# A change to a kernel

A Trainium2 kernel in Tile for eight cores. Each change is traced through the code before it is run; then its result is given, and at the end why.

## The inputs

From the reference program:

~~~python
D_MODEL = 1024
BATCH = 1
SEQ = 1024
DEPTH = 2
D_PLE = 256
N_MIXERS = 2
GDN_HEADS = 8
GDN_DK = 128
GDN_DV = 128
GDN_CONV = 4
GDN_CHUNK = 64
GDN_QK = GDN_HEADS * GDN_DK
GDN_V = GDN_HEADS * GDN_DV
GDN_IN = 2 * GDN_QK + 2 * GDN_V + 2 * GDN_HEADS
FOX_HEADS = 16
FOX_DH = 64
FOX_BLOCK = 128
FOX_W = FOX_HEADS * FOX_DH
FOX_IN = 4 * FOX_W + FOX_HEADS
N_GDN = (DEPTH + 1) // 2
N_FOX = DEPTH // 2
DN_ALPHA = (2 * DEPTH) ** 0.25
DN_BETA = (8 * DEPTH) ** -0.25
LN_EPS = 1e-5
RMS_EPS = 1e-6
kernel_name = 'hybrid_gdn_fox_deepnorm_ple'
F32 = jnp.float32
_drawn_inputs = setup_float32
def setup_float32(seed: int = 0) -> dict:
    key = jax.random.key(0)
    ks = jax.random.split(key, 20)
    nrm = jax.random.normal
    x = nrm(ks[0], (BATCH, SEQ, D_MODEL), F32)
    p = nrm(ks[1], (DEPTH, BATCH, SEQ, D_PLE), F32)
    ln_g = 1.0 + 0.02 * nrm(ks[2], (DEPTH, D_MODEL), F32)
    ln_b = 0.02 * nrm(ks[3], (DEPTH, D_MODEL), F32)
    ple_w_gate = nrm(ks[4], (DEPTH, D_MODEL, D_MODEL), F32) * D_MODEL ** -0.5
    ple_w_proj = nrm(ks[5], (DEPTH, D_PLE, D_MODEL), F32) * D_PLE ** -0.5
    gdn_w_in = nrm(ks[6], (N_GDN, D_MODEL, GDN_IN), F32) * D_MODEL ** -0.5
    gdn_conv_w = nrm(ks[7], (N_GDN, GDN_CONV, 2 * GDN_QK + GDN_V), F32) * GDN_CONV ** -0.5
    gdn_a_log = jnp.log(jax.random.uniform(ks[8], (N_GDN, GDN_HEADS), F32, 1.0, 16.0))
    dt = jnp.exp(jax.random.uniform(ks[9], (N_GDN, GDN_HEADS), F32, np.log(1e-3), np.log(1e-1)))
    gdn_dt_bias = dt + jnp.log(-jnp.expm1(-dt))
    gdn_norm_g = 1.0 + 0.02 * nrm(ks[10], (N_GDN, GDN_DV), F32)
    gdn_w_out = nrm(ks[11], (N_GDN, GDN_V, D_MODEL), F32) * (GDN_V ** -0.5) * DN_BETA
    fox_w_in = nrm(ks[12], (N_FOX, D_MODEL, FOX_IN), F32) * D_MODEL ** -0.5
    fox_b_f = jax.random.uniform(ks[13], (N_FOX, FOX_HEADS), F32, 1.0, 5.0)
    fox_q_norm_g = 1.0 + 0.02 * nrm(ks[14], (N_FOX, FOX_DH), F32)
    fox_k_norm_g = 1.0 + 0.02 * nrm(ks[15], (N_FOX, FOX_DH), F32)
    fox_w_out = nrm(ks[16], (N_FOX, FOX_W, D_MODEL), F32) * (FOX_W ** -0.5) * DN_BETA
    return {'x': x, 'p': p, 'ln_g': ln_g, 'ln_b': ln_b, 'ple_w_gate': ple_w_gate,
            'ple_w_proj': ple_w_proj, 'gdn_w_in': gdn_w_in, 'gdn_conv_w': gdn_conv_w,
            'gdn_a_log': gdn_a_log, 'gdn_dt_bias': gdn_dt_bias, 'gdn_norm_g': gdn_norm_g,
            'gdn_w_out': gdn_w_out, 'fox_w_in': fox_w_in, 'fox_b_f': fox_b_f,
            'fox_q_norm_g': fox_q_norm_g, 'fox_k_norm_g': fox_k_norm_g, 'fox_w_out': fox_w_out}
def setup_float32(seed=0):
    import zlib
    import numpy as np
    out = dict(_drawn_inputs(seed))
    spreads = {}
    factors = {'gdn_norm_g': 8.0, 'fox_q_norm_g': 8.0, 'fox_k_norm_g': 8.0}
    for name, (base, spread) in spreads.items():
        noise = np.random.default_rng([zlib.crc32(name.encode()), seed]).standard_normal(out[name].shape)
        drawn = base * np.exp(spread * noise) if base else spread * noise
        out[name] = __import__('jax').numpy.asarray(drawn.astype(out[name].dtype))
    for name, factor in factors.items():
        out[name] = (out[name] * factor).astype(out[name].dtype)
    return out
def setup_inputs():
    return {k: jnp.asarray(v).astype(jnp.bfloat16) for k, v in setup_float32(0).items()}
~~~

## The kernel

This version passes the check below. Parts that the changes do not touch are left out, as marked.

~~~python
import numpy as np
import ml_dtypes
from concourse import mybir
import concourse.bass as bass
from concourse.replica_groups import get_cc_xor_peer_info
BF = mybir.dt.bfloat16
F32 = mybir.dt.float32
AF = mybir.ActivationFunctionType
OP = mybir.AluOpType
AX = mybir.AxisListType
ALPHA = 4.0 ** 0.25
BIG = 1e30
# ... lines 13 to 37 left out
        for cc in range(8):
# ... lines 39 to 46 left out
def kernel(tc, ins, outs):
    nc = tc.nc
    V, A, P, T, SY = nc.vector, nc.scalar, nc.gpsimd, nc.tensor, nc.sync
# ... lines 50 to 65 left out
    with tc.sbuf_pool(name="main", bufs=1) as mp:
        cb = mp.tile([128, NCB, 128], BF, name="cb")
        ch = mp.tile([128, 8, 64], BF, name="ch")
        cf = mp.tile([128, 2, 128], F32, name="cf")
        ident = cb[:, 0, :]
        triu, ones = cf[:, 0, :], cf[:, 1, :]
        xown = mp.tile([128, 1024], BF, name="xown")
        oT = mp.tile([128, 8, 128], BF, name="oT")
        oR = mp.tile([128, 8, 128], BF, name="oR")
# ... lines 75 to 86 stand in the diff
        x2 = mp.tile([128, 1024], BF, name="x2")
        x2T = mp.tile([128, 8, 128], BF, name="x2T")
        mhalf = mp.tile([128, 16], F32, name="mhalf")
        P.memset(mhalf[:], -0.5)
        mtmp = mp.tile([128, 1], F32, name="mtmp")
        epst = mp.tile([128, 2], F32, name="epst")
        P.memset(epst[:, 0:1], 1e-6)
        P.memset(epst[:, 1:2], 1e-5)
        def rsqa(dst, src, e, scale=1.0):
            A.activation(dst, src, AF.Sqrt, scale=scale, bias=epst[:, e:e + 1])
            V.reciprocal(dst, dst)
        def rsq(dst, src, eps, scale=1.0):
# ... lines 99 to 104 stand in the diff
            xn = wout
            xT = gp.tile([128, 8, 1024], BF, name="xT")
            wz = gp.tile([128, 8, 128], BF, name="wz")
# ... lines 108 to 115 left out
            ngf = gp.tile([128, 1], F32, name="ngf")
            wz0 = gp.tile([128, 256], BF, name="wz0")
            wproj = gp.tile([128, 4, 1024], BF, name="wproj")
# ... lines 119 to 140 left out
            SY.dma_start(out=ch[:].rearrange("p a b -> p (a b)"), in_=ch_d[:, :])
            ldw(2)
            SY.dma_start(out=wz[:], in_=gwv[:, :, bass.ds(pid * 128 + 3072, 128)])
            SY.dma_start(out=ngc[:], in_=ins["gdn_norm_g"].rearrange("o d -> d o"))
            for l in range(2):
                SY.dma_start(out=pown[:, l, :], in_=ins["p"][l, 0][bass.ds(pid * 128, 128), :])
                for k in range(2):
                    SY.dma_start(out=wproj[:, 2 * l + k, :], in_=ins["ple_w_proj"][l][k * 128:(k + 1) * 128, :])
            SY.dma_start(out=xown[:], in_=x[bass.ds(pid * 128, 128), :])
# ... lines 150 to 157 stand in the diff
            for g in range(3):
                V.memset(hT[:, g, 0:3], 0.0)
            qkv = [gp.tile([128, 8, 128], BF, name=n) for n in ("qs", "ks", "vs")]
            ba = gp.tile([128, 8, 2], F32, name="ba")
            A.activation(mtmp[:], mhalf[:, 0:1], AF.Exp)
            def warm0(n, tag):
                w_ = PA(tag, [128, 256])
                for _ in range(n):
                    T.matmul(w_[:], lhsT=wz0[:, 0:128], rhs=wz0[:], start=True, stop=True)
# ... lines 167 to 169 left out
            def xpose(b):
                tp = PA(("x", "r")[b % 2], [128, 8, 128], BF)
# ... lines 172 to 178 left out
            def proj_in(g, b0, nb, tag="pj", after=None):
                n = nb * 128
                hp = PA(tag, [128, n])
                for k in range(8):
                    T.matmul(hp[:], lhsT=wqkv[:, g, k, :], rhs=xT[:, k, b0 * 128:b0 * 128 + n], start=k == 0, stop=k == 7)
                dst = hT[:, g, 3 + b0 * 128:3 + b0 * 128 + n]
                if g == 0:
                    A.copy(dst, hp[:])
                elif after is not None:
                    with tc.issue_after(after):
# ... lines 189 to 195 stand in the diff
                    t0 = (h * 4 + b) * 128
                    for j in range(4):
                        T.matmul(cp[:, b, :], lhsT=hT[:, g, t0 + j:t0 + j + 128], rhs=dg[:, g * 4 + j, :], start=j == 0, stop=j == 3)
                dst = qkv[g][:, h * 4:h * 4 + 4, :]
                if g == 1:
                    with tc.issue_after(ln_i.ins):
                        A.activation(thk[:, h, :], cp[:].rearrange("p a b -> p (a b)"), AF.Tanh, scale=0.5)
                    with tc.issue_after(gs_i.ins):
                        V.scalar_tensor_tensor(out=dst.rearrange("p a b -> p (a b)"), in0=thk[:, h, :], scalar=1.0,
                                               in1=cp[:].rearrange("p a b -> p (a b)"), op0=OP.add, op1=OP.mult)
# ... lines 206 to 212 left out
            tp = PA("t", [128, 12], BF)
# ... lines 214 to 247 left out
            eGd = gp.tile([128, 8], F32, name="eGd")
            beG = gp.tile([128, 8], F32, name="beG")
            glast = gp.tile([128, 8], F32, name="glast")
# ... lines 251 to 257 stand in the diff
            V.tensor_scalar(out=yy[:, :, 1:2], in0=ba[:, :, 1:2], scalar1=dtb[:], scalar2=None, op0=OP.add)
            ay_i = V.scalar_tensor_tensor(out=ay[:], in0=yy[:], scalar=-1.0, in1=yy[:], op0=OP.mult, op1=OP.max)
            proj_in(1, 6, 2, after=ay_i.ins)
            A.activation(nea[:], alog[:], AF.Exp)
            A.activation(ay[:], ay[:], AF.Exp, scale=-1.0)
            ln_i = A.activation(ay[:], ay[:], AF.Ln, bias=1.0)
            V.scalar_tensor_tensor(out=yy[:], in0=yy[:], scalar=0.0, in1=ay[:], op0=OP.max, op1=OP.add)
            V.tensor_scalar(out=go[:].unsqueeze(2), in0=yy[:, :, 1:2], scalar1=nea[:], scalar2=-1.0, op0=OP.mult, op1=OP.mult)
            V.tensor_scalar(out=lbt[:].unsqueeze(2), in0=yy[:, :, 0:1], scalar1=-1.0, scalar2=None, op0=OP.mult)
            gps = PA("t", [128, 2, 8])
# ... lines 268 to 288 left out
            def decay(which):
                mi = (2, 1)[which]
                for h in range(2):
# ... lines 292 to 295 left out
                    for b in range(4):
# ... lines 297 to 299 left out
                        else:
                            last = A.activation(DT[:, c, :], gr[:, b, :], AF.Exp, bias=nGc[:, c:c + 1])
                return last if which else None
            decay(0)
            last_exp = decay(1)
# ... lines 305 to 315 left out
            szg = gp.tile([128, 8, 128], BF, name="szg")
            V.tensor_copy(ngf[:], ngc[:])
            pk = []
            def sumsq(h):
                c0 = h * 4
                cs = slice(c0, c0 + 4)
# ... lines 322 to 325 left out
            def prep(h):
                c0 = h * 4
                cs = slice(c0, c0 + 4)
# ... lines 329 to 334 left out
                kk = PA(("x", "r")[h], [128, 4, 128])
# ... lines 336 to 340 left out
            def prep_q(h):
                c0 = h * 4
                cs = slice(c0, c0 + 4)
# ... lines 344 to 368 left out
            def invert(g, lev):
                s = 1 << lev
                c0 = g * 4
                cs = slice(c0, c0 + 4)
                xp = PA("x", [128, 4, 64])
# ... lines 374 to 382 left out
                if lev < 6:
                    X = Xs[lev - 1]
# ... lines 385 to 392 left out
                if lev < 6:
                    tp = PA("t", [128, 4, 64])
# ... lines 395 to 403 left out
            def mats(g):
                c0 = g * 2
                cs = slice(c0, c0 + 2)
                zp = PA("x", [128, 2, 256])
# ... lines 408 to 416 left out
            oss = gp.tile([128, 8], F32, name="oss")
            ob = gp.tile([128, 8, 128], BF, name="ob")
            osq = gp.tile([128, 2, 128], BF, name="osq")
            def chain(c):
                sp = PA("t", [128, 128])
# ... lines 422 to 424 left out
                if c == 0:
                    V.tensor_copy(Sb[1][:], sp[:])
                else:
                    V.scalar_tensor_tensor(out=Sb[c + 1][:], in0=Sb[c][:], scalar=eG[:, c, 0:1], in1=sp[:], op0=OP.mult, op1=OP.add)
            def outs_(cl, tag, tag2):
                n = len(cl)
                op_ = PA(tag, [128, n, 128])
                for b, c in enumerate(cl):
                    T.matmul(op_[:, b, :], lhsT=kda[:, c, 1, :], rhs=uw[:, c, 0, :], start=True, stop=c == 0)
                    if c > 0:
                        T.matmul(op_[:, b, :], lhsT=AQ[:, c, 1, :], rhs=Sb[c][:], start=False, stop=True)
# ... lines 436 to 448 stand in the diff
            lb_i = prep(1)
            for lev in range(7):
# ... lines 451 to 462 left out
            with tc.issue_after(lb_i.ins):
                for c in range(8):
                    V.tensor_scalar(out=dgl[:, c, :], in0=ident, scalar1=eG[:, c, 1:2], scalar2=None, op0=OP.mult)
# ... lines 466 to 469 left out
            mats(2)
            chain(4)
# ... lines 472 to 491 stand in the diff
                    T.transpose(tp[:, 2 * l + k, :], pown[:, l, k * 128:(k + 1) * 128], ident)
            A.copy(pT[:], tp[:])
# ... lines 494 to 512 stand in the diff
            SY.dma_start(out=wgate[:, k, :], in_=ins["ple_w_gate"][0][k * 128:(k + 1) * 128, :])
        fwd = ins["fox_w_in"][0].rearrange("(k p) c -> p k c", p=128)
        for k in range(8):
            SY.dma_start(out=fwqk[:, k, 0:2048], in_=fwd[:, k, 0:2048])
        SY.dma_start(out=fwqk[:, :, 2048:2064], in_=fwd[:, :, 4096:4112])
        for k in range(8):
            SY.dma_start(out=fwv[:, k, :], in_=fwd[:, k, 2048:3072])
        with tc.collective(replica_groups=GROUPS, shared_outs=[oR[:]], sems=1) as cc:
# ... lines 521 to 568 stand in the diff
            gc = fp.tile([128, 2], BF, name="gc")
            gcol = fp.tile([128, 1], F32, name="gcol")
# ... lines 571 to 595 stand in the diff
                    SY.dma_start(out=gc[hh * 64:(hh + 1) * 64, 1:2], in_=ins["fox_k_norm_g"].rearrange("o d -> d o"))
# ... lines 597 to 608 stand in the diff
                vr = fp.tile([128, 8, 130], BF, name="vrecv")
                zsnd = fp.tile([128, 8, 128], BF, name="zsnd")
                zr = fp.tile([128, 8, 128], BF, name="zr")
                qkT = fp.tile([128, 8, 2, 128], BF, name="qkT")
                P.memset(vs_[:], 1.0)
                def proj(w, c0, n):
                    p_ = PB("pj", [128, n])
                    for k in range(8):
                        T.matmul(p_[:], lhsT=x2T[:, k, :], rhs=w[:, k, c0:c0 + n], start=k == 0, stop=k == 7)
                    return p_
                fy = fp.tile([128, 16], F32, name="fy")
                fa = fp.tile([128, 16], F32, name="fa")
                lfs = fp.tile([128, 8, 2], F32, name="lfs")
                fss = fp.tile([128, 2, 16], F32, name="fss")
                fsq = fp.tile([128, 2, 16, 64], BF, name="fsq")
                fn = fp.tile([128, 2, 16, 64], BF, name="fn")
                lf = fp.tile([128, 2, 8], F32, name="lf")
                pre = fp.tile([128, 2, 8], F32, name="pre")
                nch = fp.tile([128, 16], F32, name="nch")
                auxk = fp.tile([128, 16, 68], BF, name="auxk")
                auxq = fp.tile([128, 16, 68], BF, name="auxq")
                P.memset(pre[:], 0.0)
                for a_ in (auxk, auxq):
# ... lines 632 to 644 stand in the diff
                        for j in range(4):
                            T.transpose(tp[:, j, :], fn[:, qk, hf * 8 + 2 * j:hf * 8 + 2 * j + 2, :].rearrange("p a b -> p (a b)"), ident)
                        if qk == 0:
                            V.tensor_scalar(out=qkT[:, hf * 4:hf * 4 + 4, qk, :], in0=tp[:], scalar1=gcol[:], scalar2=None, op0=OP.mult)
                        else:
                            A.copy(qkT[:, hf * 4:hf * 4 + 4, qk, :], tp[:])
                with tc.collective(replica_groups=GROUPS, shared_outs=[lfr[:], QK[0:64], vr[:], zr[:]], sems=4) as cc:
                    r0, r1, r2, r3 = cc.sems
                    fps = proj(fwqk, 2048, 16)
                    V.tensor_tensor(out=fy[:], in0=fps[:], in1=bfb[:], op=OP.add)
                    A.activation(fa[:], fy[:], AF.Abs)
                    A.activation(fa[:], fa[:], AF.Exp, scale=-1.0)
# ... lines 657 to 673 stand in the diff
                    for h in range(2):
# ... lines 675 to 693 stand in the diff
                        else:
                            V.tensor_copy(vs_[:].rearrange("p j (a d) -> p j a d", a=2)[:, 4:8, :, 0:64], p4)
                    i2 = cc.remote_dma_broadcast_einops(vr[:], vs_[:], remote_sem=r2, rearrange="R P S F -> S P R F")
                    cc.wait_inc(r2, i2, acquire=[vr[:]])
                    for hf in range(2):
                        p_ = proj(fwz, hf * 512, 512)
                        zt = fp.tile([128, 512], F32, name=f"zt{hf}")
                        A.activation(zt[:], p_[:], AF.Tanh, scale=0.5)
                        with tc.issue_after(cc_i.ins):
                            V.tensor_scalar(out=zt[:], in0=zt[:], scalar1=0.5, scalar2=0.5, op0=OP.mult, op1=OP.add)
# ... lines 704 to 715 stand in the diff
            mneg = fp.tile([128, 16, 2], F32, name="mneg")
            ob2 = fp.tile([128, 8, 128], BF, name="ob2")
            units = [[(0, 7)], [(1, 7)], [(0, 6), (0, 0)], [(1, 6), (1, 0)], [(0, 5), (0, 1)], [(1, 5), (1, 1)],
                     [(0, 4), (0, 2)], [(1, 4), (1, 2)], [(0, 3), (1, 3)]]
            with tc.sbuf_pool(name="att", bufs=6) as ap, tc.psum_pool(name="psC", bufs=1, reuse_waits="tile") as pc:
                def PC(tag, shape, bufs, dt=F32):
                    return pc.tile(shape, dt, tag=tag, name="pc_" + tag, bufs=bufs)
                def pass1(u):
# ... lines 724 to 730 stand in the diff
                                runs[-1][4] += 1
                            else:
                                runs.append([h, tb, sb, i, 1])
                        for h, tb, s0, i0, m in runs:
                            last = s0 + m == tb + 1
                            T.matmul(sp[:, i0:i0 + m, :], lhsT=QK[:, h, tb, 0, :], rhs=QK[:, h, s0:s0 + m, 1, :], start=True, stop=not last)
                            if last:
                                T.matmul(sp[:, i0 + m - 1, :], lhsT=ident, rhs=cb[:, 3, :], start=False, stop=True)
                        for h, tb, s0, i0, m in runs:
                            hb = h * 8 + tb
                            src = sp[:, i0:i0 + m, :].rearrange("p a b -> p (a b)")
                            if tb >= 4:
                                V.tensor_reduce(out=mneg[:, hb, s0 // 4:s0 // 4 + 1], in_=src, axis=AX.X, op=OP.max, negate=True)
                                if s0:
# ... lines 745 to 751 stand in the diff
                        A.copy(QK[64:68, h, tb, 0, :], tq[64:68, i, :])
                def pass2(u):
                    flat = [(i, h, tb, sb) for i, (h, tb) in enumerate(units[u]) for sb in range(tb + 1)]
                    po = PC("po", [128, 2, 65], 2)
                    pts = []
                    for bk in range(2):
                        sp = PC("s2", [128, 4, 128], 2)
                        for j, (i, h, tb, sb) in enumerate(flat[bk * 4:bk * 4 + 4]):
                            T.matmul(sp[:, j, :], lhsT=QK[:, h, sb, 1, :], rhs=QK[:, h, tb, 0, :], start=True, stop=sb != tb)
                            if sb == tb:
                                T.matmul(sp[:, j, :], lhsT=ident, rhs=cb[:, 1, :], start=False, stop=True)
                        pt = ap.tile([128, 4, 128], BF, name="pt")
                        A.activation(pt[:], sp[:], AF.Exp)
                        pts.append(pt)
                    for n, (i, h, tb, sb) in enumerate(flat):
                        T.matmul(po[:, i, :], lhsT=pts[n // 4][:, n % 4, :], rhs=vr[:, sb, h * 65:h * 65 + 65], start=sb == 0, stop=sb == tb)
                    m = len(units[u])
# ... lines 769 to 810 stand in the diff
                        if r:
                            to = get_cc_xor_peer_info(arm.logical, r)
                            for hf in range(2):
                                cc.remote_dma(og[:, r, hs[hf]], x3[:, hs[hf]], remote_sem=cc.sems[hf], pid=to.peer_pid,
                                              routing_id=to.peer_routing_id, dma_engine_mask=to.peer_dma_mask)
                        else:
                            cc.wait_entry_barrier(synchronizes=[og[:]])
                            inc = sum(bin(get_cc_xor_peer_info(arm.logical + q, q).peer_dma_mask).count("1") for q in range(1, 8))
                            for hf in range(2):
                                cc.wait_inc(cc.sems[hf], inc, acquire=[og[:, :, hs[hf]]])
# ... lines 821 to 823 left out
~~~

## The check

Each version is built for the chip and then run in the instruction-level simulator with its race detector on. The run must end, and the outputs must be finite and agree with the reference within bounds. A version can fail by a data race, a semaphore race, a deadlock, NaN or inf, wrong values, a read of memory that it has not written, or a refusal by the build. The simulator fills memory that was never written with NaN and refuses most reads of bytes that still belong to an earlier tile. Tile gives a tile its slot at its first write; tiles of one tag take their slots in the order in which the code first writes them, while other ready work may be reordered; a deadlock over slots is found when the kernel is built.

## Change 1, to the kernel above

~~~diff
--- before.py
+++ after.py
@@ -75,12 +75,13 @@
         wout = mp.tile([128, 8, 1024], BF, name="wout")
         wgate = mp.tile([128, 8, 1024], BF, name="wgate")
         fwqk = mp.tile([128, 8, 2064], BF, name="fwqk")
-        lng = mp.tile([128, 1024], BF, name="lng")
-        lnb = mp.tile([128, 1024], BF, name="lnb")
+        lng = mp.tile([128, 2, 1024], BF, name="lng")
+        lnb = mp.tile([128, 2, 1024], BF, name="lnb")
+        gbb = mp.tile([128, 32], BF, name="gbb")
+        uwr = mp.tile([2, 1024], BF, name="uwr")
         gbr = mp.tile([32, 128], BF, name="gbr")
         gbc = mp.tile([128, 32], F32, name="gbc")
-        ppj = mp.tile([128, 1024], BF, name="ppj")
-        ppjT = mp.tile([128, 8, 128], BF, name="ppjT")
+        ppj = mp.tile([128, 2, 1024], BF, name="ppj")
         fwv = mp.tile([128, 8, 1024], BF, name="fwv")
         pown = mp.tile([128, 2, 256], BF, name="pown")
         pT = mp.tile([128, 4, 128], BF, name="pT")
@@ -99,6 +100,13 @@
             n = src.shape[1]
             V.tensor_scalar(out=dst, in0=src, scalar1=scale, scalar2=eps, op0=OP.mult, op1=OP.add)
             return P.tensor_tensor(out=dst, in0=dst, in1=mhalf[:, 0:n], op=OP.pow)
+        def ln_rows(l, pst):
+            gv = gbb[:].rearrange("p (l a k) -> p l a k", l=2, a=2)
+            for hf in range(2):
+                up = pst([2, 512])
+                for k in range(8):
+                    T.matmul(up[:], lhsT=gv[:, l, :, k], rhs=wgate[:, k, hf * 512:(hf + 1) * 512], start=k == 0, stop=k == 7)
+                A.copy(uwr[:, hf * 512:(hf + 1) * 512], up[:])
         with tc.sbuf_pool(name="gdn", bufs=1) as gp, tc.psum_pool(name="psA", bufs=2) as pa:
             def PA(tag, shape, dt=F32):
                 return pa.tile(shape, dt, tag=tag, name="pa_" + tag, bufs=2)
@@ -150,8 +158,9 @@
             for l in range(2):
                 SY.dma_start(out=gbr[l * 16:l * 16 + 8, :], in_=ins["ln_g"][l].rearrange("(k p) -> k p", p=128))
                 SY.dma_start(out=gbr[l * 16 + 8:l * 16 + 16, :], in_=ins["ln_b"][l].rearrange("(k p) -> k p", p=128))
-            SY.dma_start(out=lng[:], in_=ins["ln_g"][1].partition_broadcast(128))
-            SY.dma_start(out=lnb[:], in_=ins["ln_b"][1].partition_broadcast(128))
+            for l in range(2):
+                SY.dma_start(out=lng[:, l, :], in_=ins["ln_g"][l].partition_broadcast(128))
+                SY.dma_start(out=lnb[:, l, :], in_=ins["ln_b"][l].partition_broadcast(128))
             dg = gp.tile([128, 12, 128], BF, name="dg")
             cwT = gp.tile([128, 12], F32, name="cwT")
             hT = gp.tile([128, 3, 1028], BF, name="hT")
@@ -189,7 +198,8 @@
                         V.tensor_copy(dst, hp[:])
                 else:
                     V.tensor_copy(dst, hp[:])
-            thk = gp.tile([128, 2, 512], F32, name="thk")
+            DT = gp.tile([128, 8, 128], F32, name="DT")
+            thk = DT[:].rearrange("p c n -> p (c n)").rearrange("p (h n) -> p h n", h=2)
             def conv(g, h, tag="pj"):
                 cp = PA(tag, [128, 4, 128])
                 for b in range(4):
@@ -251,7 +261,6 @@
             Gs = gp.tile([128, 3, 8], BF, name="Gs")
             Gr = gp.tile([128, 8], F32, name="Gr")
             G24 = gp.tile([24, 128], BF, name="G24")
-            DT = gp.tile([128, 8, 128], F32, name="DT")
             DN = gp.tile([128, 8, 128], F32, name="DN")
             dgl = gp.tile([128, 8, 128], BF, name="dgl")
             V.tensor_scalar(out=yy[:, :, 0:1], in0=ba[:, :, 0:1], scalar1=-1.0, scalar2=None, op0=OP.mult)
@@ -436,13 +445,13 @@
                 cs = slice(cl[0], cl[0] + n)
                 for b, c in enumerate(cl):
                     A.activation(osq[:, b, :], op_[:, b, :], AF.Square, accum_out=oss[:, c:c + 1])
-                rsqa(oss[:, cs], oss[:, cs], 0, 1.0 / 128)
+                rsq(oss[:, cs], oss[:, cs], 1e-6, 1.0 / 128)
                 for b, c in enumerate(cl):
                     V.scalar_tensor_tensor(out=ob[:, c, :], in0=op_[:, b, :], scalar=oss[:, c:c + 1], in1=szg[:, c, :], op0=OP.mult, op1=OP.mult)
                 tp = PA(tag2, [128, n, 128], BF)
                 for b, c in enumerate(cl):
-                    T.transpose(tp[:, b, :], ob[:, c, :], ident)
-                V.tensor_scalar(out=oT[:, cs, :], in0=tp[:], scalar1=ngf[:], scalar2=None, op0=OP.mult)
+                    ti = T.transpose(tp[:, b, :], ob[:, c, :], ident)
+                return ti, V.tensor_scalar(out=oT[:, cs, :], in0=tp[:], scalar1=ngf[:], scalar2=None, op0=OP.mult)
             sumsq(0)
             sumsq(1)
             prep(0)
@@ -472,20 +481,6 @@
             chain(5)
             mats(3)
             chain(6)
-            for h in range(2):
-                zp = PA("pj", [128, 4, 128])
-                for b in range(4):
-                    for k in range(8):
-                        T.matmul(zp[:, b, :], lhsT=xT[:, k, (h * 4 + b) * 128:(h * 4 + b + 1) * 128], rhs=wz[:, k, :], start=k == 0, stop=k == 7)
-                with tc.issue_after(last_exp.ins):
-                    sz = A.activation(szg[:, h * 4:h * 4 + 4, :], zp[:], AF.Silu)
-            with tc.issue_after(sz.ins):
-                A.activation(mtmp[:], epst[:, 0:1], AF.Sqrt)
-            outs_([0, 1], "x", "t")
-            outs_([2, 3], "r", "x")
-            outs_([4, 5], "r", "t")
-            outs_([6], "x", "r")
-            outs_([7], "r", "t")
             tp = PA("pj", [128, 4, 128], BF)
             for l in range(2):
                 for k in range(2):
@@ -494,19 +489,29 @@
             tp = PA("pj", [128, 32], BF)
             T.transpose(tp[:], gbr[:], ident[0:32, 0:32])
             V.tensor_copy(gbc[:], tp[:])
-            for hf in range(2):
-                pj = PA("pj", [128, 4, 128])
-                for m in range(4):
+            V.tensor_copy(gbb[:], tp[:])
+            for h in range(2):
+                zp = PA("pj", [128, 4, 128])
+                for b in range(4):
+                    for k in range(8):
+                        T.matmul(zp[:, b, :], lhsT=xT[:, k, (h * 4 + b) * 128:(h * 4 + b + 1) * 128], rhs=wz[:, k, :], start=k == 0, stop=k == 7)
+                with tc.issue_after(last_exp.ins):
+                    sz = A.activation(szg[:, h * 4:h * 4 + 4, :], zp[:], AF.Silu)
+            for l in range(2):
+                for hf in range(2):
+                    pj = PA("pj", [128, 512])
                     for k in range(2):
-                        T.matmul(pj[:, m, :], lhsT=wproj[:, k, (hf * 4 + m) * 128:(hf * 4 + m + 1) * 128], rhs=pT[:, k, :], start=k == 0, stop=k == 1)
-                A.activation(ppjT[:, hf * 4:hf * 4 + 4, :], pj[:], AF.Copy, scale=0.5)
-            for hf in range(2):
-                pj = PA("pj", [128, 512])
-                for k in range(2):
-                    T.matmul(pj[:], lhsT=pT[:, 2 + k, :], rhs=wproj[:, 2 + k, hf * 512:(hf + 1) * 512], start=k == 0, stop=k == 1)
-                A.activation(ppj[:, hf * 512:(hf + 1) * 512], pj[:], AF.Copy, scale=0.5)
-            with tc.high_priority(offset=-100):
-                warm0(24, "pj")
+                        T.matmul(pj[:], lhsT=pT[:, 2 * l + k, :], rhs=wproj[:, 2 * l + k, hf * 512:(hf + 1) * 512], start=k == 0, stop=k == 1)
+                    hs_ = slice(hf * 512, (hf + 1) * 512)
+                    A.activation(ppj[:, l, hs_], pj[:], AF.Copy, scale=0.5)
+                    P.tensor_tensor(out=lnb[:, l, hs_], in0=lnb[:, l, hs_], in1=ppj[:, l, hs_], op=OP.add)
+            outs_([0, 1], "x", "t")
+            outs_([2, 3], "r", "t")
+            outs_([4, 5], "x", "t")
+            outs_([6], "r", "t")
+            ot_i = outs_([7], "pj", "t")
+            with tc.issue_after(ot_i[0].ins):
+                ln_rows(0, lambda sh: PA("pj", sh))
         for k in range(8):
             SY.dma_start(out=wout[:, k, :], in_=ins["gdn_w_out"][0][k * 128:(k + 1) * 128, :])
         for k in range(8):
@@ -521,48 +526,57 @@
             (r,) = cc.sems
             inc = cc.remote_dma_broadcast_einops(oR[:], oT[:], remote_sem=r, rearrange="R P S F -> S P R F")
             cc.wait_inc(r, inc, acquire=[oR[:]])
-        def warm(PT, n, after=None):
-            def go_():
-                w_ = PT("w", [128, 512])
-                for _ in range(n):
-                    T.matmul(w_[:], lhsT=ident, rhs=lng[:, 0:512], start=True, stop=True)
-            if after is None:
-                go_()
-            else:
-                with tc.issue_after(after):
-                    go_()
-        def tail_ln(l, xres, wp, PT):
-            xp = wp.tile([128, 1024], F32, name="xp")
+        def tail(l, xres, xo, wp, PT, done):
+            xp = wp.tile([128, 1024], BF, name="xp")
             st = wp.tile([128, 2, 6], F32, name="st")
             mv = wp.tile([128, 2], F32, name="mv")
+            ve = wp.tile([128, 1], F32, name="ve")
             rs = wp.tile([128, 1], F32, name="rs")
-            nmr = wp.tile([128, 1], F32, name="nmr")
+            hrs = wp.tile([128, 1], F32, name="hrs")
+            ms = wp.tile([128, 2], BF, name="ms")
+            msT = wp.tile([2, 128], BF, name="msT")
             nn = wp.tile([128, 1024], BF, name="nn")
-            nT = wp.tile([128, 8, 128], BF, name="nT")
+            th = wp.tile([128, 1024], BF, name="th")
+            xT_ = wp.tile([128, 8, 128], BF, name="xT_")
             hs = [slice(0, 512), slice(512, 1024)]
             for hf in range(2):
                 yp = PT("pj", [128, 512])
                 for k in range(8):
-                    mm = T.matmul(yp[:], lhsT=oR[:, k, :], rhs=wout[:, k, hs[hf]], start=k == 0, stop=k == 7)
+                    T.matmul(yp[:], lhsT=oR[:, k, :], rhs=wout[:, k, hs[hf]], start=k == 0, stop=k == 7)
                 V.scalar_tensor_tensor(out=xp[:, hs[hf]], in0=xres[:, hs[hf]], scalar=ALPHA, in1=yp[:], op0=OP.mult, op1=OP.add)
-                V.bn_stats(out=st[:, hf, :], in_=xp[:, hs[hf]])
-            warm(PT, 10, mm.ins)
-            V.bn_aggr(out=mv[:], in_=st[:])
-            rsqa(rs[:], mv[:, 1:2], 1)
-            V.tensor_scalar(out=nn[:, hs[0]], in0=xp[:, hs[0]], scalar1=mv[:, 0:1], scalar2=rs[:], op0=OP.subtract, op1=OP.mult)
-            V.scalar_tensor_tensor(out=nmr[:], in0=mv[:, 0:1], scalar=-1.0, in1=rs[:], op0=OP.mult, op1=OP.mult)
-            A.activation(nn[:, hs[1]], xp[:, hs[1]], AF.Identity, scale=rs[:], bias=nmr[:])
-            for hf in range(2):
                 tp = PT("tp", [128, 4, 128], BF)
                 for k in range(4):
-                    T.transpose(tp[:, k, :], nn[:, hf * 512 + k * 128:hf * 512 + (k + 1) * 128], ident)
+                    T.transpose(tp[:, k, :], xp[:, hf * 512 + k * 128:hf * 512 + (k + 1) * 128], ident)
                 for k in range(4):
                     kk = hf * 4 + k
-                    if hf == 1:
-                        A.activation(nT[:, kk, :], tp[:, k, :], AF.Identity, scale=gbc[:, l * 16 + kk:l * 16 + kk + 1], bias=gbc[:, l * 16 + 8 + kk:l * 16 + 9 + kk])
+                    gcl = gbc[:, l * 16 + kk:l * 16 + kk + 1]
+                    if k < 2:
+                        V.tensor_scalar(out=xT_[:, kk, :], in0=tp[:, k, :], scalar1=gcl, scalar2=None, op0=OP.mult)
                     else:
-                        V.tensor_scalar(out=nT[:, kk, :], in0=tp[:, k, :], scalar1=gbc[:, l * 16 + kk:l * 16 + kk + 1], scalar2=gbc[:, l * 16 + 8 + kk:l * 16 + 9 + kk], op0=OP.mult, op1=OP.add)
-            return nn, nT, hs
+                        A.activation(xT_[:, kk, :], tp[:, k, :], AF.Identity, scale=gcl)
+                V.bn_stats(out=st[:, hf, :], in_=xp[:, hs[hf]])
+            V.bn_aggr(out=mv[:], in_=st[:])
+            V.tensor_scalar(out=ve[:], in0=mv[:, 1:2], scalar1=1e-5, scalar2=None, op0=OP.add)
+            P.tensor_tensor(out=rs[:], in0=ve[:], in1=mhalf[:, 0:1], op=OP.pow)
+            V.tensor_scalar(out=ms[:, 0:1], in0=mv[:, 0:1], scalar1=-1.0, scalar2=None, op0=OP.mult)
+            V.tensor_tensor(out=ms[:, 1:2], in0=ve[:], in1=rs[:], op=OP.mult)
+            V.tensor_scalar(out=hrs[:], in0=rs[:], scalar1=0.5, scalar2=None, op0=OP.mult)
+            tp = PT("tp", [2, 128], BF)
+            T.transpose(tp[:], ms[:], ident)
+            V.tensor_copy(msT[:], tp[:])
+            for hf in range(2):
+                V.tensor_scalar(out=nn[:, hs[hf]], in0=xp[:, hs[hf]], scalar1=mv[:, 0:1], scalar2=rs[:], op0=OP.subtract, op1=OP.mult)
+                V.tensor_tensor(out=nn[:, hs[hf]], in0=nn[:, hs[hf]], in1=lng[:, l, hs[hf]], op=OP.mult)
+                V.tensor_tensor(out=nn[:, hs[hf]], in0=nn[:, hs[hf]], in1=lnb[:, l, hs[hf]], op=OP.add)
+            for hf in range(2):
+                gpz = PT("pj", [128, 512])
+                for k in range(8):
+                    T.matmul(gpz[:], lhsT=xT_[:, k, :], rhs=wgate[:, k, hs[hf]], start=k == 0, stop=False)
+                T.matmul(gpz[:], lhsT=msT[:], rhs=uwr[:, hs[hf]], start=False, stop=True)
+                A.activation(th[:, hs[hf]], gpz[:], AF.Tanh, scale=hrs[:])
+                V.tensor_tensor(out=th[:, hs[hf]], in0=th[:, hs[hf]], in1=ppj[:, l, hs[hf]], op=OP.mult)
+                V.tensor_tensor(out=xo[:, hs[hf]], in0=nn[:, hs[hf]], in1=th[:, hs[hf]], op=OP.add)
+                done(hf)
         with tc.sbuf_pool(name="fox", bufs=1, reuse_waits="tile") as fp:
             fwz = fp.tile([128, 8, 1024], BF, name="fwz")
             bfb = fp.tile([128, 16], BF, name="bfb")
@@ -571,25 +585,18 @@
             QK = fp.tile([128, 2, 8, 2, 128], BF, name="QK")
             with tc.psum_pool(name="psB", bufs=2) as pb:
                 def PB(tag, shape, dt=F32):
-                    return pb.tile(shape, dt, tag=tag, name="pb_" + tag, bufs={"pj": 5, "tp": 2, "w": 1}[tag])
+                    return pb.tile(shape, dt, tag=tag, name="pb_" + tag, bufs={"pj": 6, "tp": 2}[tag])
                 P.memset(QK[64:128], 0.0)
                 with tc.sbuf_pool(name="t0", bufs=1, reuse_waits="tile") as wp:
                     V.tensor_copy(fwz[:, :, 0:1], oR[:, :, 0:1])
                     for k in range(8):
                         SY.dma_start(out=fwz[:, k, :], in_=fwd[:, k, 3072:4096])
-                    nn, nT, hs = tail_ln(0, xown, wp, PB)
-                    npT = wp.tile([128, 8, 128], BF, name="npT")
-                    thT = wp.tile([128, 8, 128], BF, name="thT")
-                    for hf in range(2):
-                        cs = slice(hf * 4, hf * 4 + 4)
-                        V.tensor_tensor(out=npT[:, cs, :], in0=nT[:, cs, :], in1=ppjT[:, cs, :], op=OP.add)
-                        gpz = PB("pj", [128, 4, 128])
-                        for m in range(4):
-                            for k in range(8):
-                                T.matmul(gpz[:, m, :], lhsT=wgate[:, k, (hf * 4 + m) * 128:(hf * 4 + m + 1) * 128], rhs=nT[:, k, :], start=k == 0, stop=k == 7)
-                        A.activation(thT[:, cs, :], gpz[:], AF.Tanh, scale=0.5)
-                        V.tensor_tensor(out=thT[:, cs, :], in0=thT[:, cs, :], in1=ppjT[:, cs, :], op=OP.mult)
-                        V.tensor_tensor(out=x2T[:, cs, :], in0=npT[:, cs, :], in1=thT[:, cs, :], op=OP.add)
+                    def to_x2T(hf):
+                        tp = PB("tp", [128, 4, 128], BF)
+                        for k in range(4):
+                            T.transpose(tp[:, k, :], x2[:, hf * 512 + k * 128:hf * 512 + (k + 1) * 128], ident)
+                        V.tensor_copy(x2T[:, hf * 4:hf * 4 + 4, :], tp[:])
+                    tail(0, xown, x2, wp, PB, to_x2T)
                 SY.dma_start(out=bfb[:], in_=ins["fox_b_f"][0].partition_broadcast(128))
                 for hh in range(2):
                     SY.dma_start(out=gc[hh * 64:(hh + 1) * 64, 0:1], in_=ins["fox_q_norm_g"].rearrange("o d -> d o"))
@@ -597,12 +604,6 @@
                 V.scalar_tensor_tensor(out=gcol[:], in0=gc[:, 0:1], scalar=0.125, in1=gc[:, 1:2], op0=OP.mult, op1=OP.mult)
                 for h in range(2):
                     SY.dma_start(out=QK[64:68, h, :, 0, :], in_=qr_d[:, h * 1024:(h + 1) * 1024].rearrange("a (b c) -> a b c", c=128))
-                def x2_natural():
-                    for hf in range(2):
-                        tp = PB("tp", [128, 4, 128], BF)
-                        for k in range(4):
-                            T.transpose(tp[:, k, :], x2T[:, hf * 4 + k, :], ident)
-                        V.tensor_copy(x2[:, hf * 512:(hf + 1) * 512], tp[:].rearrange("p a b -> p (a b)"))
                 lfsnd = fp.tile([128, 8, 6], BF, name="lfsnd")
                 lfr = fp.tile([128, 8, 6], BF, name="lfr")
                 vs_ = fp.tile([128, 8, 130], BF, name="vsend")
@@ -632,13 +633,14 @@
                     P.memset(a_[:], 0.0)
                 P.memset(auxk[:, :, 64:65], 1.0)
                 P.memset(auxq[:, :, 65:68], 1.0)
-                def qk_proj(qk):
+                def qk_proj(qk, after):
                     for hf in range(2):
                         hs = slice(hf * 8, hf * 8 + 8)
                         p_ = proj(fwqk, qk * 1024 + hf * 512, 512)
                         p3 = p_[:].rearrange("p (h d) -> p h d", d=64)
                         A.activation(fsq[:, qk, hs, :], p3, AF.Square)
-                        V.tensor_reduce(out=fss[:, qk, hs], in_=fsq[:, qk, hs, :], axis=AX.X, op=OP.add)
+                        with tc.issue_after(after.ins):
+                            V.tensor_reduce(out=fss[:, qk, hs], in_=fsq[:, qk, hs, :], axis=AX.X, op=OP.add)
                         rsqa(fss[:, qk, hs], fss[:, qk, hs], 0, 1.0 / 64)
                         V.tensor_tensor(out=fn[:, qk, hs, :], in0=p3, in1=bcl(fss[:, qk, hs], 64), op=OP.mult)
                         tp = PB("tp", [128, 4, 128], BF)
@@ -657,17 +659,12 @@
                     A.activation(fa[:], fa[:], AF.Ln, bias=1.0)
                     V.scalar_tensor_tensor(out=lfs[:].rearrange("p a b -> p (a b)"), in0=fy[:], scalar=0.0, in1=fa[:], op0=OP.min, op1=OP.subtract)
                     for i in range(3):
-                        V.tensor_copy(lfsnd[:, :, 2 * i:2 * i + 2], lfs[:])
+                        lf_i = V.tensor_copy(lfsnd[:, :, 2 * i:2 * i + 2], lfs[:])
                         if i < 2:
                             V.tensor_tensor(out=lfs[:], in0=lfs[:], in1=lfsnd[:, :, 2 * i:2 * i + 2], op=OP.subtract)
                     i0 = cc.remote_dma_broadcast_einops(lfr[:], lfsnd[:], remote_sem=r0, rearrange="R P S F -> S P R F")
                     cc.wait_inc(r0, i0, acquire=[lfr[:]])
-                    qk_proj(0)
-                    qk_proj(1)
-                    i1 = 0
-                    for h in range(2):
-                        i1 += cc.remote_dma_broadcast_einops(QK[0:64, h].rearrange("p b q t -> p b (q t)"), qkT[h * 64:h * 64 + 64].rearrange("p b q t -> p b (q t)"), remote_sem=r1, rearrange="R P S F -> S P R F")
-                    cc.wait_inc(r1, i1, acquire=[QK[0:64]])
+                    qk_proj(0, lf_i)
                     lfv = lf[:].rearrange("p h b -> p b h")
                     V.tensor_tensor(out=lfv, in0=lfr[:, :, 4:6], in1=lfr[:, :, 2:4], op=OP.add)
                     V.tensor_tensor(out=lfv, in0=lfv, in1=lfr[:, :, 0:2], op=OP.add)
@@ -675,19 +672,25 @@
                         V.tensor_tensor_scan(out=pre[:, h, 1:8], data0=ones[:, 0:7], data1=lf[:, h, 0:7], initial=0.0, op0=OP.mult, op1=OP.add)
                     cps = PB("tp", [128, 16])
                     T.matmul(cps[:], lhsT=triu, rhs=lf[:].rearrange("p h b -> p (h b)"), start=True, stop=False)
-                    T.matmul(cps[:], lhsT=ones, rhs=pre[:].rearrange("p h b -> p (h b)"), start=False, stop=True)
+                    cps_i = T.matmul(cps[:], lhsT=ones, rhs=pre[:].rearrange("p h b -> p (h b)"), start=False, stop=True)
                     V.tensor_scalar(out=nch[:], in0=cps[:], scalar1=-1.0, scalar2=None, op0=OP.mult)
                     for i in range(3):
-                        V.tensor_copy(auxk[:, :, 65 + i], nch[:])
+                        ax_i = V.tensor_copy(auxk[:, :, 65 + i], nch[:])
                         if i < 2:
                             V.tensor_tensor(out=nch[:], in0=nch[:], in1=auxk[:, :, 65 + i], op=OP.subtract)
+                    qk_proj(1, ax_i)
+                    i1 = 0
+                    for h in range(2):
+                        i1 += cc.remote_dma_broadcast_einops(QK[0:64, h].rearrange("p b q t -> p b (q t)"), qkT[h * 64:h * 64 + 64].rearrange("p b q t -> p b (q t)"), remote_sem=r1, rearrange="R P S F -> S P R F")
+                    cc.wait_inc(r1, i1, acquire=[QK[0:64]])
                     for h in range(2):
                         tp = PB("tp", [68, 8, 128], BF)
                         for b in range(8):
-                            T.transpose(tp[:, b, :], auxk[:, h * 8 + b, :], ident)
+                            aux_i = T.transpose(tp[:, b, :], auxk[:, h * 8 + b, :], ident)
                         cc_i = V.tensor_copy(QK[64:68, h, :, 1, :], tp[64:68, :, :])
                     for hf in range(2):
-                        p_ = proj(fwv, hf * 512, 512)
+                        with tc.issue_after((cps_i, aux_i)[hf].ins):
+                            p_ = proj(fwv, hf * 512, 512)
                         p4 = p_[:].rearrange("p (j a d) -> p j a d", a=2, d=64)
                         if hf == 0:
                             A.copy(vs_[:].rearrange("p j (a d) -> p j a d", a=2)[:, 0:4, :, 0:64], p4)
@@ -704,12 +707,11 @@
                             V.tensor_tensor(out=zsnd[:, hf * 4:hf * 4 + 4, :].rearrange("p a b -> p (a b)"), in0=zt[:], in1=p_[:], op=OP.mult)
                     i3 = cc.remote_dma_broadcast_einops(zr[:], zsnd[:], remote_sem=r3, rearrange="R P S F -> S P R F")
                     cc.wait_inc(r3, i3, acquire=[zr[:]])
-                x2_natural()
-            V.tensor_copy(wout[:, :, 0:1], zr[:, :, 0:1])
+            V.tensor_copy(wgate[:, :, 0:1], zr[:, :, 0:1])
+            for k in range(8):
+                SY.dma_start(out=wgate[:, k, :], in_=ins["ple_w_gate"][1][k * 128:(k + 1) * 128, :])
             for k in range(8):
                 SY.dma_start(out=wout[:, k, :], in_=ins["fox_w_out"][0][k * 128:(k + 1) * 128, :])
-            for k in range(8):
-                SY.dma_start(out=wgate[:, k, :], in_=ins["ple_w_gate"][1][k * 128:(k + 1) * 128, :])
             og = fp.tile([128, 8, 1024], BF, name="og")
             for hf in range(2):
                 P.memset(og[:, 1:8, hf * 512:(hf + 1) * 512], 0.0)
@@ -724,7 +726,7 @@
                     flat = [(h, tb, sb) for h, tb in units[u] for sb in range(tb + 1)]
                     for bk in range(2):
                         blocks = flat[bk * 4:bk * 4 + 4]
-                        sp = PC("s1", [128, 4, 128], 3)
+                        sp = PC("s1", [128, 4, 128], 2)
                         runs = []
                         for i, (h, tb, sb) in enumerate(blocks):
                             if runs and runs[-1][0] == h and runs[-1][1] == tb:
@@ -745,7 +747,7 @@
                                     V.tensor_tensor(out=auxq[:, hb, 64:65], in0=mneg[:, hb, 0:1], in1=mneg[:, hb, 1:2], op=OP.min)
                             else:
                                 V.tensor_reduce(out=auxq[:, hb, 64:65], in_=src, axis=AX.X, op=OP.max, negate=True)
-                    tq = PC("tq", [68, 2, 128], 1, BF)
+                    tq = PC("tq", [68, 2, 128], 2, BF)
                     for i, (h, tb) in enumerate(units[u]):
                         T.transpose(tq[:, i, :], auxq[:, h * 8 + tb, :], ident)
                     for i, (h, tb) in enumerate(units[u]):
@@ -769,42 +771,36 @@
                     rl = ap.tile([128, 2], F32, name="rl")
                     V.reciprocal(rl[:, 0:m].unsqueeze(2), po[:, 0:m, 64:65])
                     for i, (h, tb) in enumerate(units[u]):
-                        V.scalar_tensor_tensor(out=ob2[:, tb, h * 64:h * 64 + 64], in0=po[:, i, 0:64], scalar=rl[:, i:i + 1], in1=zr[:, tb, h * 64:h * 64 + 64], op0=OP.mult, op1=OP.mult)
+                        last = V.scalar_tensor_tensor(out=ob2[:, tb, h * 64:h * 64 + 64], in0=po[:, i, 0:64], scalar=rl[:, i:i + 1], in1=zr[:, tb, h * 64:h * 64 + 64], op0=OP.mult, op1=OP.mult)
                     if u % 2 == 1 or u == 8:
                         tbs = [tb for _, tb in units[u]] if u < 8 else [3]
-                        tp = PC("tq", [128, 2, 128], 1, BF)
+                        tp = PC("tq", [128, 2, 128], 2, BF)
                         for i, tb in enumerate(tbs):
                             T.transpose(tp[:, i, :], ob2[:, tb, :], ident)
                         for i, tb in enumerate(tbs):
                             A.copy(oT[:, tb, :], tp[:, i, :])
+                    return last
                 U = len(units)
-                for s in range(U + 2):
-                    if s >= 2:
-                        pass2(s - 2)
+                for s in range(U + 3):
+                    last = pass2(s - 3) if s >= 3 else None
+                    if s == U + 1:
+                        ln_rows(1, lambda sh: PC("s1", sh, 2))
                     if s < U:
-                        pass1(s)
+                        if last is None:
+                            pass1(s)
+                        else:
+                            with tc.issue_after(last.ins):
+                                pass1(s)
             with tc.collective(replica_groups=GROUPS, shared_outs=[oR[:]], sems=1) as cc:
                 (r,) = cc.sems
                 inc = cc.remote_dma_broadcast_einops(oR[:], oT[:], remote_sem=r, rearrange="R P S F -> S P R F")
                 cc.wait_inc(r, inc, acquire=[oR[:]])
             with tc.sbuf_pool(name="fin", bufs=1, reuse_waits="tile") as wp, tc.psum_pool(name="psD", bufs=2, reuse_waits="tile") as pd:
                 def PD(tag, shape, dt=F32):
-                    return pd.tile(shape, dt, tag=tag, name="pd_" + tag, bufs=1 if tag == "w" else 2)
+                    return pd.tile(shape, dt, tag=tag, name="pd_" + tag, bufs={"pj": 4, "tp": 2}[tag])
                 x3 = wp.tile([128, 1024], BF, name="x3")
-                warm(PD, 8)
-                nn, nT, hs = tail_ln(1, x2, wp, PD)
-                th = wp.tile([128, 1024], BF, name="th")
-                for hf in range(2):
-                    V.tensor_tensor(out=nn[:, hs[hf]], in0=nn[:, hs[hf]], in1=lng[:, hs[hf]], op=OP.mult)
-                    V.tensor_tensor(out=nn[:, hs[hf]], in0=nn[:, hs[hf]], in1=lnb[:, hs[hf]], op=OP.add)
-                    V.tensor_tensor(out=nn[:, hs[hf]], in0=nn[:, hs[hf]], in1=ppj[:, hs[hf]], op=OP.add)
-                for hf in range(2):
-                    gpz = PD("pj", [128, 512])
-                    for k in range(8):
-                        T.matmul(gpz[:], lhsT=nT[:, k, :], rhs=wgate[:, k, hs[hf]], start=k == 0, stop=k == 7)
-                    A.activation(th[:, hs[hf]], gpz[:], AF.Tanh, scale=0.5)
-                    V.tensor_tensor(out=th[:, hs[hf]], in0=th[:, hs[hf]], in1=ppj[:, hs[hf]], op=OP.mult)
-                    V.tensor_tensor(out=x3[:, hs[hf]], in0=nn[:, hs[hf]], in1=th[:, hs[hf]], op=OP.add)
+                tail(1, x2, x3, wp, PD, lambda hf: None)
+                hs = [slice(0, 512), slice(512, 1024)]
                 with tc.collective(replica_groups=GROUPS, shared_outs=[og[:]], sems=2) as cc:
                     for arm in tc.SwitchCoreId([mybir.EngineType.Pool], n=128):
                         r = arm.logical % 8
~~~

### Trace

1. The hunks in order:
   - Main pool: `lng`, `lnb` and `ppj` gain a layer axis, `gbb` and `uwr` are new, and `ppjT` goes.
   - `ln_rows(l, pst)` is new. It reads `gbb` and `wgate`, and writes `uwr` through a [2, 512] PSUM tile.
   - The loads of `lng` and `lnb` now cover both layers.
   - `thk` becomes a view of `DT`, and `DT` is created earlier.
   - `outs_` uses `rsq` in place of `rsqa` and returns two instructions.
   - The end of the gdn block is reordered. It adds the `gbb` copy, a Pool add of `ppj` into `lnb`, new tags for `outs_`, and `ln_rows(0, ...)` on tag "pj".
   - `tail_ln` and `warm` give way to `tail`.
   - psB becomes "pj" 6 and "tp" 2; `to_x2T` replaces `x2_natural`.
   - `qk_proj` takes `after`, and the gate sums move between its two calls.
   - The reloads of `wgate` and `wout` swap places, with the touch on `wgate`.
   - psC: "s1" 2 and "tq" 2; pass2 lags by three; `ln_rows(1, ...)` uses "s1".
   - psD: "pj" 4 and "tp" 2, and the final block calls `tail`.

2. Main pool bytes per partition: `lng`, `lnb` and `ppj` grow by 2048 each, `uwr` takes 2048, `gbb` 64, and `ppjT` frees 2048, so the growth is 6208. In gdn `thk` frees 2 x 512 x 4 = 4096. In "t0" `xp` halves and `npT` and `thT` go. The growth is small and the total cannot be formed because `NCB` and other sizes are left out.

3. `ln_rows` as algebra. `gbr` rows are l*16+k for the gain and l*16+8+k for the bias, and the transpose keeps that as the column of `gbb`. The view `"p (l a k)"` with l=2, a=2 gives k=8, so `gv[:, l, :, k]` is [128, 2] holding gain and bias of chunk k. Each half has 8 matmuls with K=128, M=2, N=512, which is one 2 KiB bank. `uwr` becomes row 0 = g·W and row 1 = b·W. Shapes and flags are legal.

4. Who writes the operands of `ln_rows(0)`? `gbb` is written by `V.tensor_copy(gbb[:], tp[:])` earlier in the same block. The other operand is `rhs=wgate[:, k, hf * 512:(hf + 1) * 512]`. The call stands at the end of the gdn block. The printed load of the layer 0 gate is `SY.dma_start(out=wgate[:, k, :], in_=ins["ple_w_gate"][0][k * 128:(k + 1) * 128, :])`, after that block, following the `wout` loads.

5. Could the dependency be drawn the other way, with the matmul waiting for that DMA? Tile records each access as it is traced. The matmuls are traced first, so the later DMA is a write after a read and waits for them. `issue_after(ot_i[0].ins)` adds only a TensorE order behind the last transpose, nothing towards the DMA. Run by hand: hf=0, k=0 reads `wgate[:, 0, 0:512]`; hf=0, k=7 reads `wgate[:, 7, 0:512]`; hf=1, k=7 reads `wgate[:, 7, 512:1024]`. All 16 reads precede the first gate DMA.

6. Might an earlier line fill `wgate`? It is a single-buffer tile of the main pool, created beside `wout`. The alias that is printed is `xn = wout`, not `wgate`. The diff adds no earlier gate load, and the one printed load of layer 0 already served the old `tail_ln` path. The left-out lines of the gdn block would have to write the gate a second time; no printed line does. So the rows `uwr` come from unwritten bytes, which are NaN in the simulator. These reach `gpz` through `T.matmul(gpz[:], lhsT=msT[:], rhs=uwr[:, hs[hf]], ...)`.

7. Does layer 1 share this? There `wgate` gets the touch from `zr` and the eight DMAs from `ple_w_gate[1]`, all traced before `ln_rows(1, ...)` at s = U+1 = 10. The touch also waits for the layer 0 matmuls. `uwr` is rewritten after the layer 0 tail has read it, a tracked write after read. Layer 1 is in order.

8. `tail`: `ve` = var + 1e-5, `rs` = ve^-0.5, `ms` = [-mean, sqrt(ve)], `msT` is [2, 128]. `gpz` = (x·g)W - mean·gW + std·bW, and `hrs` = 0.5·rs scales it to half the gate. `lnb` holds b + ppj, so `nn` + tanh·`ppj` equals the normalised row plus sigmoid times the projection. Formula correct. The Pool `pow` and adds touch SBUF only, as the PSUM page of the Trainium skill requires of GpSimd.

9. PSUM counts: psA has x, r, t, pj at 2 each, 8 banks. psB is 6 + 2 = 8, and tag "w" has no user left. psC is s1 2, s2 2, po 2, tq 2 = 8. psD is 6. All fit.

10. `thk` as `DT`: is a tanh result overwritten too early by `decay`? `V.scalar_tensor_tensor(... in0=thk[:, h, :] ...)` reads the same tile before `decay` writes `DT[:, c, :]`, so Tile orders the pair. `DT` is created before `conv` uses it. No fault.

11. Pipeline order: the Vector reductions in `qk_proj(0, lf_i)` and `qk_proj(1, ax_i)` are ordered behind Vector instructions traced earlier, and `cps_i` and `aux_i` precede the `fwv` projections. Pass 1 at s=3 follows pass2(0); trips s=0..8 run pass1, s=3..11 run pass2. The edges point backward in trace order, so no cycle appears.

12. Weighing: buffers, banks, algebra and queue edges hold. The read of `wgate` by `ln_rows(0)` precedes its printed first write on every schedule. The forecast is a failure as a read of memory never written; NaN in `uwr` would be the consequence, ranked second.

Verdict before the run: it reads memory that it has not written, or goes out of bounds (chance of passing: 5 in 100).

### Result

The version read memory that it had not written, or went out of bounds.

~~~text
concourse.bass_interp.WorkerFailure: Worker process crashed during simulation: 1 (exit code 1), 2 (exit code 1), 3 (exit code 1), 4 (exit code 1), 5 (exit code 1), 6 (exit code 1), 7 (exit code 1), 8 (exit code 1)
Worker 1 raised RuntimeError: Attempt to read data for sbuf tensor wgate_108 (id: 13) accessed memory that's uninitialized
(The other workers' errors are in this exception's `raised`, and on stderr.)
~~~

## Trying a fix

Steps 4 to 6 of the trace found this fault. Worker 1's message names SBUF tensor `wgate_108` (id: 13), the tile that `ln_rows(0, ...)` reads before its printed load. The repair traces the eight layer 0 gate DMAs ahead of that call; layer 1 already has that order.

~~~diff
--- before.py
+++ after.py
@@ -511,10 +511,10 @@
             outs_([6], "r", "t")
             ot_i = outs_([7], "pj", "t")
+            for k in range(8):
+                SY.dma_start(out=wgate[:, k, :], in_=ins["ple_w_gate"][0][k * 128:(k + 1) * 128, :])
             with tc.issue_after(ot_i[0].ins):
                 ln_rows(0, lambda sh: PA("pj", sh))
         for k in range(8):
             SY.dma_start(out=wout[:, k, :], in_=ins["gdn_w_out"][0][k * 128:(k + 1) * 128, :])
-        for k in range(8):
-            SY.dma_start(out=wgate[:, k, :], in_=ins["ple_w_gate"][0][k * 128:(k + 1) * 128, :])
         fwd = ins["fox_w_in"][0].rearrange("(k p) c -> p k c", p=128)
         for k in range(8):
~~~

Each gate DMA now precedes the matmuls in the trace, so Tile makes them wait for the data. The tile is in the main pool, so no space or bank count changes, and the DMAs wait for no printed user. The remaining risk is a fault hidden by the first one: a numerical error from the bf16 `xp` and `ms` in `tail`, or a race in the reordered fox block. The run should pass. Chance of passing: 84 in 100.

The patched version passed the check.

The pass confirms that tracing the eight layer 0 gate DMAs before `ln_rows(0, ...)` cures the fault; the patched version was not run on a chip. The patch is one hunk that moves the two lines of the load loop, and it changes nothing else. No part of the change is given up, and no order is added beyond what the data needs. The risks that the forecast named, the bf16 `xp` and `ms` and the fox block's order, did not show. No other printed place needs mending.

## Why change 1 failed

Tile takes a read's source from the writes traced before it; a later DMA is a write after a read. The rule comes from the code's order, and the simulator adds that most reads of unwritten SBUF are refused, this matmul's read of `wgate` among them. Before the change, the gate was first read in the layer 0 tail, after its load.

A chip would be harmed too (not run): it would multiply whatever bytes lie in SBUF, `uwr` would be garbage, and it enters `gpz` and so the output.

The trace in hindsight. The forecast was right, with the right cause. Steps 4 and 5 decided it, and they hold. Step 6 rested partly on left-out lines, since an earlier gate load could have stood there; the message settles that none had filled `wgate` by the failing read. It inferred NaN reaching `gpz`; the simulator stopped at the read itself, the outcome that step 12 ranked first. Recounts agree: growth 6208 bytes, 16 matmuls before the first gate DMA, 8 banks in psA, psB and psC, 6 in psD, s = 10 for `ln_rows(1)`. The formula of step 8 and the orders of step 11 were not reached by the failing run. The lines of step 10 are traced before the failing read, but that run stopped before any output was compared. The patched version keeps all these lines and passed.

To carry over. When a change adds an earlier reader of a buffer filled by a DMA, find that DMA's place in the code's order: a load written after the new read becomes a write that waits for it, not its source.
